# A change to a kernel

A Trainium2 kernel in Tile. Each change is traced through the code before it is run; then its result is given, and at the end why.

## The inputs

From the reference program:

~~~python
D_MODEL = 1024
BATCH = 1
SEQ = 1024
DEPTH = 1
DEC_BATCH = 8
DEC_SEQ = 8
PAST_LEN = 8192
PAGE_SIZE = 128
MIX_WIDTH = D_MODEL
A_GROUPS = 4
A_WIDTH = MIX_WIDTH // 2
A_CH = A_WIDTH // A_GROUPS
CHUNK = 128
R_HEADS = 4
R_WIDTH = MIX_WIDTH - A_WIDTH
R_DK = R_WIDTH // R_HEADS
R_DV = R_WIDTH // R_HEADS
RET_CHUNK = 128
ROPE_BASE = 10000.0
IN_WIDTH = 2 * A_WIDTH + 4 * R_WIDTH
N_MEM = 256
CA_HEADS = 4
CA_DH = D_MODEL // CA_HEADS
PEER_HEADS = 8
PEER_KEYS = 128
PEER_EXPERTS = PEER_KEYS * PEER_KEYS
PEER_TOPK = 16
PEER_DKEY = 256
PEER_DHALF = PEER_DKEY // 2
PEER_BLOCK = 128
ALPHA = (2 * DEPTH) ** 0.25
BETA = (8 * DEPTH) ** -0.25
LN_EPS = 1e-5
kernel_name = 'hybrid_gmlp_retention_peer_step'
_first_inputs = setup_inputs
_narrow_inputs = setup_inputs
~~~

The reference program's inputs, by name, type and shape:

~~~text
x_prompt: float32 [1, 1024, 1024]
x_sample: float32 [8, 8, 1024]
mem_prompt: float32 [1, 256, 1024]
cache_mem_k: float32 [1, 8, 256, 4, 256]
cache_mem_v: float32 [1, 8, 256, 4, 256]
state_ret: float32 [1, 8, 4, 128, 128]
w_in: float32 [1, 1024, 3072]
w_s: float32 [1, 4, 128, 128]
b_s: float32 [1, 4, 128]
gate_ln_g: float32 [1, 4, 128]
gate_ln_b: float32 [1, 4, 128]
ret_gn_g: float32 [1, 4, 128]
ret_gn_b: float32 [1, 4, 128]
w_o: float32 [1, 1024, 1024]
ln1_g: float32 [1, 1024]
ln1_b: float32 [1, 1024]
ca_wq: float32 [1, 1024, 1024]
ca_wk: float32 [1, 1024, 1024]
ca_wv: float32 [1, 1024, 1024]
ca_wo: float32 [1, 1024, 1024]
ln2_g: float32 [1, 1024]
ln2_b: float32 [1, 1024]
peer_wq: float32 [1, 1024, 2048]
peer_subkeys: float32 [1, 8, 2, 128, 128]
peer_u: float32 [1, 16384, 1024]
peer_v: float32 [1, 16384, 1024]
ln3_g: float32 [1, 1024]
ln3_b: float32 [1, 1024]
~~~

## The kernel

This version passes the check below.

~~~python
from contextlib import ExitStack
import numpy as np
import concourse.bass as bass
import concourse.tile as tile
from concourse import mybir
from concourse._compat import with_exitstack
F32 = mybir.dt.float32
F32R = mybir.dt.float32r
I32 = mybir.dt.int32
U32 = mybir.dt.uint32
AF = mybir.ActivationFunctionType
ALU = mybir.AluOpType
AX = mybir.AxisListType
D = 1024
NT = 8
SMP = 8
KB = 8
QK = 2
ALPHA = 2.0 ** 0.25
EPS = 1e-5
GAM = [1.0 - 2.0 ** (-5.0 - h) for h in range(4)]
BATCHES = [[0], [1, 2], [3, 8], [4, 5], [6, 7]]
NWB = 5
NG = 6
LAG = 3
NFL = 5
GT = [0, 1, 2, 3, 8]
DT = [4, 5, 6, 7]
FB = 2
COST_G = 2.2
NEG = -3.0e38
def rows(t):
    return 64 if t == SMP else 128
C_OFF = {}
def _consts():
    f = np.float32
    i = np.arange(128, dtype=np.float64)
    cols = []
    off = [0]
    def put(name, a):
        a = np.asarray(a, np.float64).astype(f)
        full = np.zeros((128, int(np.prod(a.shape[1:]))), f)
        full[: a.shape[0]] = a.reshape(a.shape[0], -1)
        C_OFF[name] = (off[0], full.shape[1])
        off[0] += full.shape[1]
        cols.append(full)
    put("ident", np.eye(128))
    inv = (f(1.0) / (f(10000.0) ** (np.arange(64, dtype=f) / f(64)))).astype(f)
    pos = np.zeros((9, 128), f)
    for t in range(8):
        pos[t] = np.arange(128) + 128 * t
    pos[8] = 8192 + np.arange(128) % 8
    ang = (pos[:, :, None] * inv[None, None, :]).astype(f)
    global ROT
    ROT = np.ascontiguousarray(np.stack([np.cos(ang), np.sin(ang)], 2).reshape(9, 128, 128).astype(f))
    g = np.array(GAM)
    s = i[:64] % 8
    bb = i[:64] // 8
    put("qd", np.stack([g[None] ** (i[:, None] + 1), np.pad(g[None] ** (s[:, None] + 1), ((0, 64), (0, 0)))], 1))
    put("kd", np.stack([g[None] ** (127 - i[:, None]), np.pad(g[None] ** (7 - s[:, None]), ((0, 64), (0, 0)))], 1))
    m = (i[None, :] >= i[:, None])[:, None, :] * g[None, :, None] ** (-(i[:, None, None] + 1))
    put("mask", m)
    ms = ((s[None, :] >= s[:, None]) & (bb[None, :] == bb[:, None]))[:, None, :] * g[None, :, None] ** (-(s[:, None, None] + 1))
    put("mask_s", ms)
    put("tri", (i[None, :] >= i[:, None]) * 1.0)
    put("tri_s", ((s[None, :] >= s[:, None]) & (bb[None, :] == bb[:, None])) * 1.0)
    put("bm", (bb[:, None] == np.arange(8)[None]) * 1.0)
    put("iota", np.tile(np.arange(128.0)[None], (128, 1)))
    put("i16", np.tile(np.arange(16.0)[None], (128, 1)))
    return np.concatenate(cols, 1)
CONST = _consts()
class Weights:
    def __init__(self, nc, pool, seq, src):
        self.nc, self.pool, self.seq, self.src = nc, pool, seq, src
        self.tiles = {}
        self.loaded = 0
        self.done = 0
        self.load()
    def load(self):
        while self.loaded < len(self.seq) and self.loaded < self.done + NWB:
            name, c, q = self.seq[self.loaded]
            w = self.pool.tile([128, QK, 512], F32, name="w", tag="w", bufs=NWB)
            self.nc.sync.dma_start(w, self.src[name][c, q])
            self.tiles[self.loaded] = w
            self.loaded += 1
    def mm(self, i, p, lT, last):
        for k in range(KB):
            u = (KB // QK) * i + k // QK
            self.nc.tensor.matmul(p, lhsT=lT(k), rhs=self.tiles[u][:, k % QK, :], start=k == 0, stop=k == KB - 1)
            if last and k % QK == QK - 1:
                del self.tiles[u]
                self.done += 1
                self.load()
@with_exitstack
def body(ctx: ExitStack, tc: tile.TileContext, a):
    nc = tc.nc
    pg = ctx.enter_context(tc.tile_pool(name="pg", bufs=1))
    pc = ctx.enter_context(tc.tile_pool(name="pc", bufs=1, space=bass.MemoryType.PSUM))
    dr = ctx.enter_context(tc.tile_pool(name="dr", bufs=1, space=bass.MemoryType.DRAM))
    ctx.enter_context(tc.manual_schedule())
    fctx = ExitStack()
    sb = fctx.enter_context(tc.tile_pool(name="sb", bufs=1))
    ps = fctx.enter_context(tc.tile_pool(name="ps", bufs=1, space=bass.MemoryType.PSUM))
    def T(shape, tag, bufs=1, dt=F32):
        return sb.tile(shape, dt, name=tag, tag=tag, bufs=bufs)
    def TG(shape, tag, bufs=1, dt=F32):
        return pg.tile(shape, dt, name=tag, tag=tag, bufs=bufs)
    def MM():
        return ps.tile([128, 512], F32, name="mm", tag="mm", bufs=3)
    def SM():
        return ps.tile([128, 512], F32, name="sm", tag="sm", bufs=3)
    def bc(ap1d, n, P=128):
        return bass.AP(tensor=ap1d.tensor, offset=ap1d.offset, ap=[[0, P], [1, n]])
    cst = TG([128, CONST.shape[1]], "cst")
    nc.scalar.dma_start(cst, a["const"])
    def C(name, P=128):
        o, n = C_OFF[name]
        return cst[:P, o:o + n]
    ident = C("ident")
    i16 = C("i16")
    iota = C("iota")
    gsc = dr.tile([16, 128, 128, 32], F32, name="gsc")
    x2Td = {t: dr.tile([128, 8, 128], F32, name=f"x2T{t}") for t in DT}
    qdv = C("qd").rearrange("p (t h) -> p t h", t=2)
    kdv = C("kd").rearrange("p (t h) -> p t h", t=2)
    maskv = C("mask").rearrange("p (h i) -> p h i", h=4)
    maskv_s = C("mask_s").rearrange("p (h i) -> p h i", h=4)
    seq = []
    plan = []
    for bi, batch in enumerate(BATCHES):
        for name, n in (("w_in", 6), ("wk", 2), ("wv", 2), ("w_o", 2), ("wq", 2), ("wo", 2), ("pq", 4)):
            if name in ("wk", "wv") and bi:
                continue
            for c in range(n):
                plan.append((bi, name, c))
                for q in range(KB // QK):
                    seq.append((name, c, q))
    wsT = T([128, 4, 128], "wsT")
    wsS = T([64, 4, 64], "wsS")
    bsT = T([128, 4], "bsT")
    bsS = T([64, 4], "bsS")
    memkT = T([128, 8, 256], "memkT")
    memv = T([128, 2, 1024], "memv")
    S = T([128, 4, 128], "S")
    gl = T([128, 4, 512], "gl")
    diag = None
    mhalf = TG([128, 1], "mhalf")
    nc.vector.memset(mhalf, -0.5)
    def load_small():
        nc.scalar.dma_start(wsT, a["wsT"])
        nc.scalar.dma_start(wsS, a["wsS"])
        nc.scalar.dma_start(bsT, a["bsT"])
        nc.scalar.dma_start(bsS, a["bsS"])
        for j, n in enumerate(("gate_ln_g", "gate_ln_b", "ret_gn_g", "ret_gn_b")):
            nc.scalar.dma_start(gl[:, j, :], bc(a[n], 512))
        nc.vector.tensor_tensor(wsT, wsT, C("tri").unsqueeze(1).to_broadcast([128, 4, 128]), op=ALU.mult)
        nc.vector.tensor_tensor(wsS, wsS, C("tri_s", 64).unsqueeze(1).to_broadcast([64, 4, 64]), op=ALU.mult)
        nc.vector.memset(S, 0.0)
    done = {}
    st = {}
    def stats(src, P, n, tag):
        b = TG([128, 2, 6], "bn_" + tag, 2)
        w = min(n, 512)
        for j in range(n // w):
            nc.vector.bn_stats(b[:P, j, :], src[:, j * w:(j + 1) * w])
        mv = TG([128, 4], "mv_" + tag, 3)
        nc.vector.bn_aggr(mv[:P, 0:2], b[:P, :n // w, :].rearrange("p a b -> p (a b)"))
        nc.vector.tensor_scalar(mv[:P, 2:3], mv[:P, 1:2], EPS, None, op0=ALU.add)
        nc.gpsimd.tensor_tensor(mv[:P, 2:3], mv[:P, 2:3], mhalf[:P], op=ALU.pow)
        nc.vector.scalar_tensor_tensor(mv[:P, 3:4], mv[:P, 0:1], -1.0, mv[:P, 2:3], op0=ALU.mult, op1=ALU.mult)
        return mv
    def norm(out, src, mv, P):
        nc.scalar.activation(out, src, AF.Identity, bias=mv[:P, 3:4], scale=mv[:P, 2:3])
    def transposes(src, P, n):
        p = SM()
        for j in range(n):
            nc.tensor.transpose(p[:, j * P:(j + 1) * P], src[:P, j * 128:(j + 1) * 128], ident[:P, :P])
        return p
    def post_gate(t, c, p):
        P = rows(t)
        uv = T([128, 512], "g1", 3)
        nc.scalar.activation(uv[:P], p[:P], AF.Gelu_apprx_tanh)
        van = uv[:, 256:512]
        for j in range(2):
            g = 2 * c + j
            mv = stats(uv[:P, 256 + j * 128:384 + j * 128], P, 128, "g")
            norm(van[:P, j * 128:(j + 1) * 128], uv[:P, 256 + j * 128:384 + j * 128], mv, P)
        nc.vector.tensor_mul(van[:P], van[:P], gl[:P, 0, c * 256:(c + 1) * 256])
        nc.vector.tensor_add(van[:P], van[:P], gl[:P, 1, c * 256:(c + 1) * 256])
        if t == SMP:
            nc.scalar.dma_start(a["gv_out"][:, c * 256:(c + 1) * 256], van[:64])
        yield
        m = SM()
        w, b = (wsS, bsS) if t == SMP else (wsT, bsT)
        for j in range(2):
            g = 2 * c + j
            nc.tensor.matmul(m[:P, j * 128:(j + 1) * 128], lhsT=w[:, g, :], rhs=van[:P, j * 128:(j + 1) * 128],
                             start=True, stop=True)
        for j in range(2):
            g = 2 * c + j
            nc.vector.scalar_tensor_tensor(st["cat", t][:P, g * 128:(g + 1) * 128], m[:P, j * 128:(j + 1) * 128],
                                           b[:, g:g + 1], uv[:P, j * 128:(j + 1) * 128], op0=ALU.add, op1=ALU.mult)
        yield
    def post_ret(t, h, p):
        P = rows(t)
        smp = t == SMP
        kind = int(smp)
        r = T([128, 5, 128], "ret", 3)
        q, k, v, sg, kd = (r[:P, j, :] for j in range(5))
        nc.scalar.activation(v, p[:P, 256:384], AF.Copy)
        th = T([128, 128], "th", 2)
        nc.scalar.activation(th[:P], p[:P, 384:512], AF.Tanh, scale=0.5)
        co, si = st["rot", t][:P, 0:64], st["rot", t][:P, 64:128]
        tm = T([128, 2, 2, 64], "rt", 1)
        for j, dst, sc in ((0, q, qdv[:P, kind, h:h + 1]), (1, k, 128.0 ** -0.5)):
            x1 = p[:P, j * 128:j * 128 + 64]
            x2 = p[:P, j * 128 + 64:j * 128 + 128]
            stt = nc.vector.scalar_tensor_tensor
            stt(tm[:P, j, 0, :], x2, sc, si, op0=ALU.mult, op1=ALU.mult)
            stt(tm[:P, j, 1, :], x1, sc, si, op0=ALU.mult, op1=ALU.mult)
            stt(dst[:, 0:64], x1, sc, co, op0=ALU.mult, op1=ALU.mult)
            stt(dst[:, 64:128], x2, sc, co, op0=ALU.mult, op1=ALU.mult)
            nc.vector.tensor_sub(dst[:, 0:64], dst[:, 0:64], tm[:P, j, 0, :])
            nc.vector.tensor_add(dst[:, 64:128], dst[:, 64:128], tm[:P, j, 1, :])
        nc.vector.scalar_tensor_tensor(sg, th[:P], 1.0, p[:P, 384:512], op0=ALU.add, op1=ALU.mult)
        nc.scalar.activation(kd, k, AF.Copy, scale=kdv[:P, kind, h:h + 1])
        yield
        tp = SM()
        nc.tensor.transpose(tp[:, 0:P], q, ident[:P, :P])
        nc.tensor.transpose(tp[:, 128:128 + P], k, ident[:P, :P])
        qk = T([128, 2, 128], "g2", 3)
        nc.scalar.activation(qk[:, :, :P], tp[:, :256].rearrange("p (a b) -> p a b", a=2)[:, :, :P], AF.Copy)
        if smp:
            big = T([128, 4096], "big")
            S8, vm, sn = (big[:, j * 1024:(j + 1) * 1024].rearrange("p (b e) -> p b e", b=8) for j in range(3))
            dg = big[:, 3072:3648]
            nc.vector.memset(dg, 0.0)
            nc.sync.dma_start(S8, a["state"].rearrange("(b h) p e -> h p b e", h=4)[h])
            nc.vector.tensor_copy(dg.rearrange("p (b x) -> p b x", x=72)[:, :, 0:8],
                                  tp[:, :64].rearrange("p (b x) -> p b x", x=8))
            nc.vector.tensor_tensor(vm[:64], v.unsqueeze(1).to_broadcast([64, 8, 128]),
                                    C("bm", 64).unsqueeze(2).to_broadcast([64, 8, 128]), op=ALU.mult)
        yield
        ip = SM()
        nc.tensor.matmul(ip[:P, :P], lhsT=qk[:, 1, :P], rhs=qk[:, 0, :P], start=True, stop=True)
        im = T([128, 128], "im", 2)
        nc.vector.tensor_mul(im[:P, :P], ip[:P, :P], (maskv_s if smp else maskv)[:P, h, :])
        yield
        op = SM()
        nc.tensor.matmul(op[:P, :128], lhsT=im[:P, :P], rhs=v, start=True, stop=False)
        if smp:
            for b in range(8):
                nc.tensor.matmul(op[:P, :128], lhsT=dg[:, b * 64:b * 64 + 64], rhs=S8[:, b, :],
                                 start=False, stop=b == 7)
            for j in range(2):
                kv = SM()
                nc.tensor.matmul(kv, lhsT=kd, rhs=vm[:64, 4 * j:4 * j + 4, :].rearrange("p a b -> p (a b)"),
                                 start=True, stop=True)
                nc.vector.scalar_tensor_tensor(sn[:, 4 * j:4 * j + 4, :].rearrange("p a b -> p (a b)"),
                                               S8[:, 4 * j:4 * j + 4, :].rearrange("p a b -> p (a b)"), GAM[h] ** 8, kv,
                                               op0=ALU.mult, op1=ALU.add)
            nc.scalar.dma_start(a["rs_out"].rearrange("(b h) p e -> h p b e", h=4)[h], sn)
        else:
            nc.tensor.matmul(op[:P, :128], lhsT=qk[:, 0, :], rhs=S[:, h, :], start=False, stop=True)
            kv = SM()
            nc.tensor.matmul(kv[:, :128], lhsT=kd, rhs=v, start=True, stop=True)
            nc.vector.scalar_tensor_tensor(S[:, h, :], S[:, h, :], GAM[h] ** 128, kv[:, :128], op0=ALU.mult,
                                           op1=ALU.add)
            if t == NT - 1:
                nc.scalar.dma_start(a["rp_out"][h], S[:, h, :])
        mv = stats(op[:P, :128], P, 128, "r")
        on = T([128, 128], "on", 2)
        norm(on[:P], op[:P, :128], mv, P)
        nc.vector.tensor_mul(on[:P], on[:P], gl[:P, 2, h * 128:(h + 1) * 128])
        nc.vector.tensor_add(on[:P], on[:P], gl[:P, 3, h * 128:(h + 1) * 128])
        nc.vector.scalar_tensor_tensor(st["cat", t][:P, 512 + h * 128:640 + h * 128], sg, 0.5, on[:P], op0=ALU.mult,
                                       op1=ALU.mult)
        yield
    def to_aT(src, t, key):
        P = rows(t)
        aT = T([128, 8, 128], "aT", 3)
        st[key, t] = aT
        for j in range(2):
            p = transposes(src[:, j * 512:(j + 1) * 512], P, 4)
            dst = aT[:, 4 * j:4 * j + 4, :P]
            nc.scalar.activation(dst, p[:, :4 * P].rearrange("p (a b) -> p a b", a=4), AF.Copy)
    def post_cat(t):
        to_aT(st.pop(("cat", t)), t, "catT")
        yield
    def xslice(t):
        return a["xs"] if t == SMP else a["xp"][t * 128:(t + 1) * 128, :]
    def post_res(t, c, p, key, res, which):
        P = rows(t)
        if c == 0:
            if res is None:
                x = T([128, 1024], "nat", 4)
                nc.sync.dma_start(x[:P], xslice(t))
                st["res", t] = x
            else:
                st["res", t] = st.pop((res, t))
            st["pre", t] = T([128, 1024], "nat", 4)
        pre = st["pre", t]
        nc.vector.scalar_tensor_tensor(pre[:P, c * 512:(c + 1) * 512], st["res", t][:P, c * 512:(c + 1) * 512], ALPHA,
                                       p[:P], op0=ALU.mult, op1=ALU.add)
        if c == 0:
            yield
            return
        del st["res", t], st["pre", t]
        mv = stats(pre[:P], P, 1024, "l")
        norm(pre[:P], pre[:P], mv, P)
        g = st["ln", which]
        nc.vector.tensor_mul(pre[:P], pre[:P], g[:P, 0, :])
        nc.vector.tensor_add(pre[:P], pre[:P], g[:P, 1, :])
        if key == "x2":
            x2 = dr.tile([P, 1024], F32, name=f"x2d{t}")
            nc.sync.dma_start(x2, pre[:P])
            done["x2", t] = x2
        else:
            st[key, t] = pre
        yield
        to_aT(pre[:P], t, key + "T")
        if key == "x2" and t in DT:
            nc.sync.dma_start(x2Td[t], st["x2T", t])
        yield
    def load_ln(which):
        g = T([128, 2, 1024], "lng", 1)
        for j, n in enumerate("gb"):
            nc.sync.dma_start(g[:, j, :], bc(a[f"ln{which}_{n}"], 1024))
        st["ln", which] = g
    def softmax(sc, P):
        mx = T([128, 4], "mx", 2)
        nc.vector.tensor_reduce(mx[:P, 0:2], sc[:P].rearrange("p (h m) -> p h m", h=2), axis=AX.X, op=ALU.max,
                                negate=True)
        p = T([128, 512], "g3", 3)
        for j in range(2):
            nc.scalar.activation(p[:P, j * 256:(j + 1) * 256], sc[:P, j * 256:(j + 1) * 256], AF.Exp,
                                 bias=mx[:P, j:j + 1], accum_out=mx[:P, 2 + j:3 + j])
        nc.vector.reciprocal(mx[:P, 2:4], mx[:P, 2:4])
        for j in range(2):
            nc.vector.tensor_scalar(p[:P, j * 256:(j + 1) * 256], p[:P, j * 256:(j + 1) * 256], mx[:P, 2 + j:3 + j], None,
                                    op0=ALU.mult)
        return p
    def post_att(t, c, p):
        P = rows(t)
        qc = T([128, 512], "g1", 3)
        nc.scalar.activation(qc[:P], p[:P], AF.Copy, scale=1.0 / 16.0)
        yield
        tp = transposes(qc[:P], P, 4)
        qT = T([128, 4, 128], "g2", 3)
        nc.scalar.activation(qT, tp.rearrange("p (a b) -> p a b", a=4), AF.Copy)
        yield
        sc = SM()
        for j in range(4):
            nc.tensor.matmul(sc[:, (j // 2) * 256:(j // 2 + 1) * 256], lhsT=qT[:, j, :], rhs=memkT[:, 4 * c + j, :],
                             start=j % 2 == 0, stop=j % 2 == 1)
        pr = softmax(sc, P)
        yield
        tp = transposes(pr[:P], P, 4)
        pT = T([128, 4, 128], "g4", 2)
        nc.scalar.activation(pT, tp.rearrange("p (a b) -> p a b", a=4), AF.Copy)
        if c == 0:
            st["caT", t] = T([128, 8, 128], "aT", 3)
        yield
        cp = SM()
        for d in range(4):
            for mb in range(2):
                nc.tensor.matmul(cp[:, d * 128:(d + 1) * 128],
                                 lhsT=memv[:, mb, c * 512 + d * 128:c * 512 + (d + 1) * 128],
                                 rhs=pT[:, (d // 2) * 2 + mb, :], start=mb == 0, stop=mb == 1)
        nc.scalar.activation(st["caT", t][:, 4 * c:4 * c + 4, :P], cp[:, :4 * P].rearrange("p (a b) -> p a b", a=4),
                             AF.Copy)
        yield
    def post_att_s(c, p):
        t = SMP
        big = T([128, 4096], "big")
        ring = [big[:, j * 512:(j + 1) * 512].rearrange("p (a b) -> p a b", a=2) for j in range(5)]
        dg = big[:, 2560:3712].rearrange("p (d x) -> p d x", d=2)
        nc.vector.memset(dg, 0.0)
        dgv = dg.rearrange("p d (b x) -> p d b x", x=72)[:, :, :, 0:8]
        qc = T([128, 512], "g1", 3)
        nc.scalar.activation(qc[:64], p[:64], AF.Copy, scale=1.0 / 16.0)
        if c == 0:
            st["caT", t] = T([128, 8, 128], "aT", 3)
        tp = transposes(qc[:64], 64, 4)
        qT = T([128, 4, 128], "g2", 3)
        nc.scalar.activation(qT[:, :, :64], tp[:, :256].rearrange("p (a b) -> p a b", a=4), AF.Copy)
        sc = SM()
        for h in range(2):
            nc.vector.tensor_copy(dgv, qT[:, 2 * h:2 * h + 2, :64].rearrange("p d (b x) -> p d b x", x=8))
            for b in range(8):
                kb = ring[(8 * h + b) % 5]
                nc.sync.dma_start(kb, a["ckT"][b, 2 * c + h])
                for j in range(2):
                    nc.tensor.matmul(sc[:64, h * 256:(h + 1) * 256], lhsT=dg[:, j, b * 64:b * 64 + 64], rhs=kb[:, j, :],
                                     start=b == 0 and j == 0, stop=b == 7 and j == 1)
        pr = softmax(sc, 64)
        tp = transposes(pr[:64], 64, 4)
        pT = T([128, 4, 128], "g4", 2)
        nc.scalar.activation(pT[:, :, :64], tp[:, :256].rearrange("p (a b) -> p a b", a=4), AF.Copy)
        cp = SM()
        for h in range(2):
            nc.vector.tensor_copy(dgv, pT[:, 2 * h:2 * h + 2, :64].rearrange("p d (b x) -> p d b x", x=8))
            for b in range(8):
                vb = ring[(16 + 8 * h + b) % 5]
                nc.sync.dma_start(vb, a["cv"][b].rearrange("(mb p) d -> p mb d", p=128)[:, :, c * 512 + h * 256:c * 512 + h * 256 + 256])
                for mb in range(2):
                    nc.tensor.matmul(cp[:64, h * 256:(h + 1) * 256], lhsT=dg[:, mb, b * 64:b * 64 + 64], rhs=vb[:, mb, :],
                                     start=b == 0 and mb == 0, stop=b == 7 and mb == 1)
        ca = T([128, 512], "g1", 3)
        nc.scalar.activation(ca[:64], cp[:64], AF.Copy)
        cp = transposes(ca[:64], 64, 4)
        nc.scalar.activation(st["caT", t][:, 4 * c:4 * c + 4, :64], cp[:, :256].rearrange("p (a b) -> p a b", a=4), AF.Copy)
        yield
    def post_peer(t, c, p, sub):
        P = rows(t)
        dn = t in DT
        if c == 0:
            st["eid", t] = T([128, 2, 128], "eid", 2)
            if dn:
                done["gw", t] = T([128, 128], "gwd", 2)
            else:
                done["gw", t] = TG([128, 128], "gw", NFL)
                done["ix", t] = TG([128, 128], "ix", NFL, I32)
                done["ixT", t] = TG([128, 128], "ixT", NFL, I32)
        q = T([128, 512], "g1", 3)
        nc.scalar.activation(q[:P], p[:P], AF.Copy)
        yield
        tp = transposes(q[:P], P, 4)
        qT = T([128, 4, 128], "g2", 3)
        nc.scalar.activation(qT[:, :, :P], tp[:, :4 * P].rearrange("p (a b) -> p a b", a=4), AF.Copy)
        yield
        sp = SM()
        for j in range(4):
            nc.tensor.matmul(sp[:P, j * 128:(j + 1) * 128], lhsT=qT[:, j, :P], rhs=sub[:, j, :], start=True,
                             stop=True)
        s = T([128, 512], "g3", 3)
        nc.scalar.activation(s[:P], sp[:P], AF.Copy)
        yield
        sv = T([128, 4, 16], "sv", 2)
        si = T([128, 4, 16], "si", 2, U32)
        for j in range(4):
            x = s[:P, j * 128:(j + 1) * 128]
            nc.vector.max(sv[:P, j, 0:8], x)
            nc.vector.max_index(si[:P, j, 0:8], sv[:P, j, 0:8], x)
            nc.vector.match_replace(x, sv[:P, j, 0:8], x, NEG)
            nc.vector.max(sv[:P, j, 8:16], x)
            nc.vector.max_index(si[:P, j, 8:16], sv[:P, j, 8:16], x)
            if j == 1:
                yield
        sif = T([128, 4, 16], "sif", 2)
        nc.vector.tensor_copy(sif[:P], si[:P])
        yield
        cd = T([128, 2, 256], "g4", 2)
        svv = sv[:P].rearrange("p (h c) e -> p h c e", c=2)
        for j in range(2):
            nc.vector.tensor_tensor(cd[:P, j].rearrange("p (x y) -> p x y", x=16),
                                    svv[:, j, 0, :].unsqueeze(2).to_broadcast([P, 16, 16]),
                                    svv[:, j, 1, :].unsqueeze(1).to_broadcast([P, 16, 16]), op=ALU.add)
        fv = T([128, 2, 16], "fv", 2)
        fi = T([128, 2, 16], "fi", 2, U32)
        for j in range(2):
            x = cd[:P, j]
            nc.vector.max(fv[:P, j, 0:8], x)
            nc.vector.max_index(fi[:P, j, 0:8], fv[:P, j, 0:8], x)
            nc.vector.match_replace(x, fv[:P, j, 0:8], x, NEG)
            nc.vector.max(fv[:P, j, 8:16], x)
            nc.vector.max_index(fi[:P, j, 8:16], fv[:P, j, 8:16], x)
        yield
        ab = T([128, 2, 2, 16], "ab", 2, U32)
        nc.vector.tensor_scalar(ab[:P, 0], fi[:P], 4, None, op0=ALU.logical_shift_right)
        nc.vector.tensor_scalar(ab[:P, 1], fi[:P], 15, None, op0=ALU.bitwise_and)
        abf = T([128, 2, 2, 16], "abf", 2)
        nc.vector.tensor_copy(abf[:P], ab[:P])
        ij = T([128, 2, 2, 16], "ij", 2)
        siv = sif[:P].rearrange("p (h c) e -> p c h e", c=2)
        for w in range(2):
            oh = T([128, 2, 16, 16], "oh", 1)
            nc.vector.tensor_tensor(oh[:P].rearrange("p h e x -> p (h e) x"),
                                    abf[:P, w].rearrange("p h e -> p (h e)").unsqueeze(2).to_broadcast([P, 32, 16]),
                                    i16[:P].unsqueeze(1).to_broadcast([P, 32, 16]), op=ALU.is_equal)
            for j in range(2):
                nc.vector.tensor_tensor(oh[:P, j], oh[:P, j], siv[:, w, j, :].unsqueeze(1).to_broadcast([P, 16, 16]),
                                        op=ALU.mult)
            nc.vector.tensor_reduce(ij[:P, w], oh[:P], axis=AX.X, op=ALU.add)
        eid = st["eid", t]
        if dn:
            nc.vector.tensor_copy(eid[:, :, c * 32:(c + 1) * 32].rearrange("p c (h e) -> p c h e", h=2), ij)
        else:
            nc.vector.scalar_tensor_tensor(eid[:P, 0, c * 32:(c + 1) * 32].rearrange("p (h e) -> p h e", h=2), ij[:P, 0],
                                           128.0, ij[:P, 1], op0=ALU.mult, op1=ALU.add)
            nc.vector.tensor_copy(done["ix", t][:P, c * 32:(c + 1) * 32], eid[:P, 0, c * 32:(c + 1) * 32])
        gw = done["gw", t]
        sm = T([128, 4], "smx", 2)
        nc.vector.tensor_scalar(sm[:P, 0:2], fv[:P, :, 0], -1.0, None, op0=ALU.mult)
        for j in range(2):
            nc.scalar.activation(gw[:P, c * 32 + j * 16:c * 32 + j * 16 + 16], fv[:P, j, :], AF.Exp, bias=sm[:P, j:j + 1],
                                 accum_out=sm[:P, 2 + j:3 + j])
        nc.vector.reciprocal(sm[:P, 2:4], sm[:P, 2:4])
        for j in range(2):
            nc.vector.tensor_scalar(gw[:P, c * 32 + j * 16:c * 32 + j * 16 + 16],
                                    gw[:P, c * 32 + j * 16:c * 32 + j * 16 + 16], sm[:P, 2 + j:3 + j], None, op0=ALU.mult)
        done["u", t, c] = True
        yield
        if c == 3 and dn:
            tp = SM()
            for j, src in enumerate((eid[:, 0, :], eid[:, 1, :], gw)):
                nc.tensor.transpose(tp[:, j * 128:(j + 1) * 128], src, ident)
            kt = T([128, 3, 128], "kt", 2)
            nc.scalar.activation(kt, tp[:, :384].rearrange("p (a b) -> p a b", a=3), AF.Copy)
            yield
            n = DT.index(t)
            while st.get("gsl"):
                yield
            st["gsl"] = True
            for q in range(4):
                gs = T([128, 128, 32], "big")
                for tt in range(0, 32, 4):
                    g4 = SM()
                    for r in range(4):
                        tok = q * 32 + tt + r
                        oh = T([128, 2, 128], "ohd", 4)
                        nc.vector.tensor_scalar(oh[:, 0, :], iota, kt[:, 1, tok:tok + 1], None, op0=ALU.is_equal)
                        nc.vector.tensor_scalar(oh[:, 1, :], iota, kt[:, 0, tok:tok + 1], kt[:, 2, tok:tok + 1],
                                                op0=ALU.is_equal, op1=ALU.mult)
                        nc.tensor.matmul(g4[:, r * 128:(r + 1) * 128], lhsT=oh[:, 0, :], rhs=oh[:, 1, :], start=True,
                                         stop=True)
                    nc.scalar.activation(gs[:, :, tt:tt + 4].rearrange("p i t -> p t i"),
                                         g4.rearrange("p (t i) -> p t i", t=4), AF.Copy)
                    if tt % 8 == 4:
                        yield
                nc.sync.dma_start(gsc[4 * n + q], gs)
            st["gsl"] = False
        elif c == 3:
            tp = SM()
            nc.tensor.transpose(tp[:, :P], eid[:P, 0, :], ident[:P, :P])
            nc.vector.tensor_copy(done["ixT", t][:, :P], tp[:, :P])
            done["v", t] = True
        yield
    active = []
    def add(t, g):
        active.append((t, g))
        step_all()
    def step_all():
        for e in list(active):
            try:
                next(e[1])
            except StopIteration:
                active.remove(e)
    def drain(t):
        while any(e[0] == t for e in active):
            step_all()
    def post_mem(which, c, mb, p):
        mk = T([128, 512], "g1", 3)
        nc.scalar.activation(mk, p, AF.Copy)
        nc.scalar.dma_start(a["mk_out" if which == "wk" else "mv_out"][mb * 128:(mb + 1) * 128, c * 512:(c + 1) * 512], mk)
        if which == "wv":
            nc.vector.tensor_copy(memv[:, mb, c * 512:(c + 1) * 512], mk)
            yield
            return
        yield
        tp = transposes(mk, 128, 4)
        nc.vector.tensor_copy(memkT[:, 4 * c:4 * c + 4, mb * 128:(mb + 1) * 128], tp.rearrange("p (a b) -> p a b", a=4))
        yield
    W = Weights(nc, sb, seq, a)
    def front():
        memT = T([128, 2, 8, 128], "big")
        for i, (bi, name, c) in enumerate(plan):
            batch = BATCHES[bi]
            if name == "w_in" and c == 0:
                while fin[0] + NFL < sum(1 for x in GT if x <= batch[-1]):
                    yield None
                for t in batch:
                    P = rows(t)
                    aT = T([128, 8, 128], "aT", 3)
                    nc.sync.dma_start(aT[:, :, :P], a["xsT"] if t == SMP else a["xpT"][t])
                    st["xT", t] = aT
                    st["cat", t] = T([128, 1024], "nat", 4)
                    st["rot", t] = T([128, 128], "rot", 3)
                    nc.scalar.dma_start(st["rot", t], a["rot"][t])
                if bi == 0:
                    load_small()
                    nc.sync.dma_start(memT, a["memT"].rearrange("m p k t -> p m k t"))
            if name == "pq":
                sub = T([128, 4, 128], "sub", 2)
                nc.sync.dma_start(sub, a["subT"][:, 4 * c:4 * c + 4, :])
            if name == "w_o" and c == 0:
                load_ln(1)
            if name == "wo" and c == 0:
                load_ln(2)
            if name in ("wk", "wv"):
                for mb in range(2):
                    p = MM()
                    W.mm(i, p, lambda k: memT[:, mb, k, :], mb == 1)
                    add("m", post_mem(name, c, mb, p))
                    yield 7.5
                continue
            if name == "wq" and c == 0:
                drain("m")
            for t in batch:
                P = rows(t)
                if c == 0:
                    if name == "w_o":
                        drain(t)
                        add(t, post_cat(t))
                    drain(t)
                key = {"w_in": "xT", "w_o": "catT", "wq": "x1T", "wo": "caT", "pq": "x2T"}[name]
                lT = st[key, t]
                p = MM()
                W.mm(i, p[:P], lambda k: lT[:, k, :P], t == batch[-1])
                if c == {"w_in": 5, "w_o": 1, "wq": 1, "wo": 1, "pq": 3}[name]:
                    del st[key, t]
                if name == "w_in":
                    add(t, post_gate(t, c, p) if c < 2 else post_ret(t, c - 2, p))
                elif name == "w_o":
                    add(t, post_res(t, c, p, "x1", None, 1))
                elif name == "wq":
                    add(t, post_att_s(c, p) if t == SMP else post_att(t, c, p))
                elif name == "wo":
                    add(t, post_res(t, c, p, "x2", "x1", 2))
                else:
                    add(t, post_peer(t, c, p, sub))
                yield 9.0
        while active:
            step_all()
            yield 3.0
    fin = [0]
    jobs = []
    for t in GT:
        P = rows(t)
        for k in range(128):
            jobs.append(("u", t, k))
        for r in range(32):
            for c in range(P // 32):
                jobs.append(("v", t, c * 32 + r))
    def finish(y, t, lg, lb):
        P = rows(t)
        mv = stats(y[:P], P, 1024, "y")
        norm(y[:P], y[:P], mv, P)
        nc.vector.tensor_mul(y[:P], y[:P], lg[:P])
        nc.vector.tensor_add(y[:P], y[:P], lb[:P])
        nc.scalar.dma_start(a["ys_out"] if t == SMP else a["yp_out"][t * 128:(t + 1) * 128, :], y[:P])
    def dense():
        ctx2 = ctx.enter_context(ExitStack())
        pd = ctx2.enter_context(tc.tile_pool(name="pd", bufs=1))
        pp = ctx2.enter_context(tc.tile_pool(name="pp", bufs=1, space=bass.MemoryType.PSUM))
        def TD(shape, tag, bufs=1, dt=F32):
            return pd.tile(shape, dt, name=tag, tag=tag, bufs=bufs)
        def split(hi, lo, raw):
            nc.scalar.activation(hi, raw, AF.Copy)
            nc.vector.tensor_tensor(lo, raw, hi.bitcast(F32), op=ALU.subtract)
        nd = len(DT)
        NB = 128
        xh = TD([128, 8, nd * 128], "xh", 1, F32R)
        xl = TD([128, 8, nd * 128], "xl", 1, F32R)
        raw, Uw, Vw, Gb = {}, {}, {}, {}
        NR = 2
        def load_u(i):
            if i < NB:
                raw["u", i] = TD([128, 8, 128], "ur", NR)
                nc.sync.dma_start(raw["u", i], a["Ud"][i])
        def load_v(i):
            if i < NB:
                raw["v", i] = TD([128, 1024], "vr", NR)
                nc.sync.dma_start(raw["v", i], a["V"][i * 128:(i + 1) * 128, :])
        def load_g(q):
            if q < NB // 4:
                Gb[q] = TD([128, 16, 4, 32], "G", 2)
                nc.sync.dma_start(Gb[q].rearrange("p g i t -> p g (i t)"),
                                  gsc[:, :, 4 * q:4 * q + 4, :].rearrange("g p i t -> p g (i t)"))
        def split_u(i):
            if i < NB:
                h, l = TD([128, 8, 128], "uh", 2, F32R), TD([128, 8, 128], "ul", 2, F32R)
                split(h, l, raw.pop(("u", i)))
                Uw[i] = (h, l)
                load_u(i + NR)
        def split_v(i):
            if i < NB:
                h, l = TD([128, 1024], "vh", FB + 1, F32R), TD([128, 1024], "vl", FB + 1, F32R)
                split(h, l, raw.pop(("v", i)))
                Vw[i] = (h, l)
                load_v(i + NR)
        lg, lb = TD([128, 1024], "lg"), TD([128, 1024], "lb")
        nc.sync.dma_start(lg, bc(a["ln3_g"], 1024))
        nc.sync.dma_start(lb, bc(a["ln3_b"], 1024))
        acc = []
        for n, t in enumerate(DT):
            r = TD([128, 1024], "vr", NR)
            r3 = r.rearrange("p (k t) -> p k t", k=8)
            nc.sync.dma_start(r3, x2Td[t])
            split(xh[:, :, n * 128:(n + 1) * 128], xl[:, :, n * 128:(n + 1) * 128], r3)
            y = TD([128, 1024], "acc", nd)
            nc.sync.dma_start(y, done["x2", t])
            acc.append(y)
        for i in range(NR):
            load_u(i)
            load_v(i)
        load_g(0)
        load_g(1)
        split_u(0)
        split_u(1)
        A = {}
        def do_h(i):
            h, l = Uw.pop(i)
            p = pp.tile([128, nd * 128], F32, name="h", tag="h", bufs=2)
            for k in range(8):
                for j, (w, x) in enumerate(((h, xh), (h, xl), (l, xh))):
                    nc.tensor.matmul(p, lhsT=w[:, k, :], rhs=x[:, k, :], start=k == 0 and j == 0, stop=k == 7 and j == 2)
            ga = TD([128, nd * 128], "ga", 2)
            nc.scalar.activation(ga, p, AF.Gelu_apprx_tanh)
            nc.vector.tensor_tensor(ga.rearrange("p (g t) -> p g t", t=32), ga.rearrange("p (g t) -> p g t", t=32),
                                    Gb[i // 4][:, :, i % 4, :], op=ALU.mult)
            ah, al = TD([128, nd * 128], "ah", 2 * FB, F32R), TD([128, nd * 128], "al", 2 * FB, F32R)
            split(ah, al, ga)
            A[i] = (ah, al)
            if i % 4 == 3:
                del Gb[i // 4]
                load_g(i // 4 + 2)
        for i in range(FB):
            do_h(i)
            split_u(i + 2)
            split_v(i)
            yield 5.5
        for f in range(NB // FB):
            for i in range((f + 1) * FB, (f + 2) * FB):
                if i < NB:
                    do_h(i)
                    split_u(i + 2)
                    yield 5.5
            for n, t in enumerate(DT):
                o = [pp.tile([128, 512], F32, name="o", tag="o", bufs=4) for _ in range(2)]
                for b in range(FB):
                    i = f * FB + b
                    for ia, iv in ((0, 0), (0, 1), (1, 0)):
                        for j in range(2):
                            nc.tensor.matmul(o[j], lhsT=A[i][ia][:, n * 128:(n + 1) * 128],
                                             rhs=Vw[i][iv][:, j * 512:(j + 1) * 512],
                                             start=b == 0 and ia + iv == 0, stop=b == FB - 1 and ia == 1)
                for j in range(2):
                    y = acc[n][:, j * 512:(j + 1) * 512]
                    nc.vector.scalar_tensor_tensor(y, y, ALPHA if f == 0 else 1.0, o[j], op0=ALU.mult, op1=ALU.add)
                if f == NB // FB - 1:
                    finish(acc[n], t, lg, lb)
                if n == nd - 1:
                    for b in range(FB):
                        del A[f * FB + b], Vw[f * FB + b]
                        split_v((f + 1) * FB + b)
                yield 2.8
    def main():
        yield from front()
        fctx.close()
        yield from dense()
    def gathers():
        Z = TG([128, 16, 64], "Z")
        nc.vector.memset(Z, 0.0)
        bufs = {}
        x2s = {}
        hd = {}
        comb = {}
        wT = {}
        fl = {}
        def use(m):
            kind, t, i = jobs[m]
            P = rows(t)
            g = bufs.pop(m)
            if kind == "u":
                if i == 0:
                    hd[t] = TG([128, 128], "hd", 1)
                nc.vector.tensor_tensor_reduce(out=g[:P], in0=g[:P], in1=x2s[t][:P], scale=1.0, scalar=0.0, op0=ALU.mult,
                                               op1=ALU.add, accum_out=hd[t][:P, i:i + 1])
                if i == 127:
                    nc.scalar.activation(hd[t][:P], hd[t][:P], AF.Gelu_apprx_tanh)
                    nc.vector.tensor_mul(hd[t][:P], hd[t][:P], done["gw", t][:P])
                    tp = pc.tile([128, 512], F32, name="cb", tag="cb", bufs=2)
                    nc.tensor.transpose(tp[:, :P], hd[t][:P], ident[:P, :P])
                    wT[t] = TG([128, 128], "wT", 1)
                    nc.vector.tensor_copy(wT[t][:, :P], tp[:, :P])
            else:
                c, r = i // 32, i % 32
                if i == 0:
                    comb[t] = [pc.tile([128, 512], F32, name="cb", tag="cb", bufs=2) for _ in range(2)]
                z = (r % 4) * 4
                if c == 0:
                    nc.vector.tensor_copy(Z[:, z:z + P // 32, 31], wT[t][:, :P].rearrange("p (c r) -> p r c", r=32)[:, r, :])
                for n in range(2):
                    nc.tensor.matmul(comb[t][n][32 * c:32 * c + 32, :], lhsT=Z[:, z + c, 31 - r:63 - r], rhs=g[:, n * 512:(n + 1) * 512],
                                     start=r == 0, stop=r == 31, tile_position=(0, 32 * c))
                if i == P - 16:
                    fl[t] = TG([128, 1024], "fy")
                    nc.sync.dma_start(fl[t][:P], done["x2", t])
                if i == P - 1:
                    fin[0] += 1
                    y = fl.pop(t)
                    lg, lb = TG([128, 1024], "gbuf", NG), TG([128, 1024], "gbuf", NG)
                    nc.sync.dma_start(lg, bc(a["ln3_g"], 1024))
                    nc.sync.dma_start(lb, bc(a["ln3_b"], 1024))
                    for n in range(2):
                        nc.vector.scalar_tensor_tensor(y[:P, n * 512:(n + 1) * 512], y[:P, n * 512:(n + 1) * 512], ALPHA,
                                                       comb[t][n][:P], op0=ALU.mult, op1=ALU.add)
                    finish(y, t, lg, lb)
        for m in range(len(jobs) + LAG):
            if m < len(jobs):
                kind, t, i = jobs[m]
                P = rows(t)
                need = ("u", t, i // 32) if kind == "u" else ("v", t)
                while need not in done:
                    yield None
                if kind == "u" and i == 0:
                    x2s[t] = TG([128, 1024], "x2g", 1)
                    nc.sync.dma_start(x2s[t][:P], done["x2", t])
                g = TG([128, 1024], "gbuf", NG)
                bufs[m] = g
                if kind == "u":
                    nc.gpsimd.indirect_dma_start(out=g[:P], out_offset=None, in_=a["U"],
                                                 in_offset=bass.IndirectOffsetOnAxis(ap=done["ix", t][:P, i:i + 1], axis=0))
                else:
                    nc.gpsimd.indirect_dma_start(out=g, out_offset=None, in_=a["V"],
                                                 in_offset=bass.IndirectOffsetOnAxis(ap=done["ixT", t][:, i:i + 1], axis=0))
            if m >= LAG:
                use(m - LAG)
            yield COST_G
    clocks = {"f": 0.0, "g": 0.0}
    gens = {"f": main(), "g": gathers()}
    while gens:
        n = min(gens, key=lambda s: clocks[s])
        try:
            d = next(gens[n])
        except StopIteration:
            del gens[n]
            continue
        if d is None:
            clocks[n] = max([clocks[o] for o in gens if o != n]) + 1e-3
        else:
            clocks[n] += d
def _w(w, n):
    w = w.reshape(KB // QK, QK, 128, n, 512)
    return np.ascontiguousarray(w.transpose(3, 0, 2, 1, 4))
def kernel(**inp):
    import concourse.bacc as _bacc
    import concourse.tile as _tile
    from concourse.bass_utils import run_bass_kernel_spmd as _run
    x = {k: np.asarray(v) for k, v in inp.items()}
    w_in = x["w_in"][0]
    A = np.arange(1024).reshape(2, 4, 128)
    R = np.arange(1024, 3072).reshape(4, 4, 128)
    cols = np.concatenate([np.concatenate([A[0, 2 * c], A[0, 2 * c + 1], A[1, 2 * c], A[1, 2 * c + 1]]) for c in range(2)]
                          + [R[:, h].reshape(-1) for h in range(4)])
    ins = {
        "const": CONST,
        "rot": ROT,
        "xp": x["x_prompt"][0],
        "xs": x["x_sample"].reshape(64, D),
        "xpT": x["x_prompt"][0].reshape(8, 128, 8, 128).transpose(0, 3, 2, 1),
        "xsT": x["x_sample"].reshape(64, 8, 128).transpose(2, 1, 0),
        "memT": x["mem_prompt"][0].reshape(2, 128, 8, 128).transpose(0, 3, 2, 1),
        "ckT": x["cache_mem_k"][0].reshape(8, 256, 4, 2, 128).transpose(0, 2, 4, 3, 1),
        "cv": x["cache_mem_v"][0].reshape(8, 256, D),
        "state": x["state_ret"][0].reshape(32, 128, 128),
        "w_in": _w(w_in[:, cols], 6),
        "wsT": x["w_s"][0].transpose(2, 0, 1),
        "wsS": np.tile(x["w_s"][0][:, :8, :8], (1, 8, 8)).transpose(2, 0, 1),
        "bsT": x["b_s"][0].T,
        "bsS": np.tile(x["b_s"][0][:, :8], (1, 8)).T,
        "subT": x["peer_subkeys"][0].reshape(16, 128, 128).transpose(2, 0, 1),
        "U": x["peer_u"][0],
        "V": x["peer_v"][0],
        "Ud": x["peer_u"][0].reshape(128, 128, 8, 128).transpose(0, 3, 2, 1),
    }
    for n in ("gate_ln_g", "gate_ln_b", "ret_gn_g", "ret_gn_b", "ln1_g", "ln1_b", "ln2_g", "ln2_b", "ln3_g", "ln3_b"):
        ins[n] = x[n].reshape(-1)
    for n, s, k in (("w_o", "w_o", 2), ("wq", "ca_wq", 2), ("wk", "ca_wk", 2), ("wv", "ca_wv", 2), ("wo", "ca_wo", 2),
                    ("pq", "peer_wq", 4)):
        ins[n] = _w(x[s][0], k)
    outs = {"yp_out": (1024, D), "ys_out": (64, D), "mk_out": (256, D), "mv_out": (256, D), "rp_out": (4, 128, 128),
            "rs_out": (32, 128, 128), "gv_out": (64, 512)}
    nc = _bacc.Bacc("TRN2", target_bir_lowering=False, num_devices=1)
    arrays, args = {}, {}
    for n, v in ins.items():
        v = np.ascontiguousarray(v)
        arrays[f"in_{n}_dram"] = v
        args[n] = nc.dram_tensor(f"in_{n}_dram", v.shape, mybir.dt.from_np(v.dtype), kind="ExternalInput").ap()
    for n, s in outs.items():
        args[n] = nc.dram_tensor(f"{n}_dram", s, F32, kind="ExternalOutput").ap()
    with _tile.TileContext(nc) as tc:
        body(tc, args)
    r = _run(nc, [arrays], core_ids=[0]).results[0]
    g = {n: r[f"{n}_dram"] for n in outs}
    return (g["yp_out"].reshape(1, 1024, D), g["ys_out"].reshape(8, 8, D), g["mk_out"].reshape(1, 1, 256, 4, 256),
            g["mv_out"].reshape(1, 1, 256, 4, 256), g["rp_out"].reshape(1, 1, 4, 128, 128),
            g["rs_out"].reshape(1, 8, 4, 128, 128), g["gv_out"].reshape(1, 8, 8, 4, 128))
~~~

## The check

Each version is built for the chip and then run in the instruction-level simulator with its race detector on. The run must end, and the outputs must be finite and agree with the reference within bounds. A version can fail by a data race, a semaphore race, a deadlock, NaN or inf, wrong values, a read of memory that it has not written, or a refusal by the build. The simulator fills memory that was never written with NaN and refuses most reads of bytes that still belong to an earlier tile. Tile gives a tile its slot at its first write; tiles of one tag take their slots in the order in which the code first writes them, while other ready work may be reordered; a deadlock over slots is found when the kernel is built.

## Change 1, to the kernel above

~~~diff
--- before.py
+++ after.py
@@ -91,6 +91,8 @@
                 del self.tiles[u]
                 self.done += 1
                 self.load()
+            if k % 2:
+                yield 2.2
 @with_exitstack
 def body(ctx: ExitStack, tc: tile.TileContext, a):
     nc = tc.nc
@@ -590,9 +592,9 @@
             if name in ("wk", "wv"):
                 for mb in range(2):
                     p = MM()
-                    W.mm(i, p, lambda k: memT[:, mb, k, :], mb == 1)
+                    yield from W.mm(i, p, lambda k: memT[:, mb, k, :], mb == 1)
                     add("m", post_mem(name, c, mb, p))
-                    yield 7.5
+                    yield 1.0
                 continue
             if name == "wq" and c == 0:
                 drain("m")
@@ -606,7 +608,7 @@
                 key = {"w_in": "xT", "w_o": "catT", "wq": "x1T", "wo": "caT", "pq": "x2T"}[name]
                 lT = st[key, t]
                 p = MM()
-                W.mm(i, p[:P], lambda k: lT[:, k, :P], t == batch[-1])
+                yield from W.mm(i, p[:P], lambda k: lT[:, k, :P], t == batch[-1])
                 if c == {"w_in": 5, "w_o": 1, "wq": 1, "wo": 1, "pq": 3}[name]:
                     del st[key, t]
                 if name == "w_in":
@@ -619,19 +621,20 @@
                     add(t, post_res(t, c, p, "x2", "x1", 2))
                 else:
                     add(t, post_peer(t, c, p, sub))
-                yield 9.0
+                yield 1.5
         while active:
             step_all()
             yield 3.0
     fin = [0]
     jobs = []
-    for t in GT:
-        P = rows(t)
-        for k in range(128):
-            jobs.append(("u", t, k))
-        for r in range(32):
-            for c in range(P // 32):
-                jobs.append(("v", t, c * 32 + r))
+    vj = []
+    for t in GT + [None]:
+        uj = [("u", t, k) for k in range(128)] if t is not None else []
+        n = max(len(uj), len(vj))
+        for i in range(n):
+            for src in (uj, vj):
+                jobs += src[i * len(src) // n:(i + 1) * len(src) // n]
+        vj = [("v", t, c * 32 + r) for r in range(32) for c in range(rows(t) // 32)] if t is not None else []
     def finish(y, t, lg, lb):
         P = rows(t)
         mv = stats(y[:P], P, 1024, "y")
@@ -705,6 +708,8 @@
             for k in range(8):
                 for j, (w, x) in enumerate(((h, xh), (h, xl), (l, xh))):
                     nc.tensor.matmul(p, lhsT=w[:, k, :], rhs=x[:, k, :], start=k == 0 and j == 0, stop=k == 7 and j == 2)
+                if k % 2 and k < 7:
+                    yield 1.35
             ga = TD([128, nd * 128], "ga", 2)
             nc.scalar.activation(ga, p, AF.Gelu_apprx_tanh)
             nc.vector.tensor_tensor(ga.rearrange("p (g t) -> p g t", t=32), ga.rearrange("p (g t) -> p g t", t=32),
@@ -716,16 +721,16 @@
                 del Gb[i // 4]
                 load_g(i // 4 + 2)
         for i in range(FB):
-            do_h(i)
+            yield from do_h(i)
             split_u(i + 2)
             split_v(i)
-            yield 5.5
+            yield 1.35
         for f in range(NB // FB):
             for i in range((f + 1) * FB, (f + 2) * FB):
                 if i < NB:
-                    do_h(i)
+                    yield from do_h(i)
                     split_u(i + 2)
-                    yield 5.5
+                    yield 1.35
             for n, t in enumerate(DT):
                 o = [pp.tile([128, 512], F32, name="o", tag="o", bufs=4) for _ in range(2)]
                 for b in range(FB):
@@ -735,6 +740,8 @@
                             nc.tensor.matmul(o[j], lhsT=A[i][ia][:, n * 128:(n + 1) * 128],
                                              rhs=Vw[i][iv][:, j * 512:(j + 1) * 512],
                                              start=b == 0 and ia + iv == 0, stop=b == FB - 1 and ia == 1)
+                    if b < FB - 1:
+                        yield 1.4
                 for j in range(2):
                     y = acc[n][:, j * 512:(j + 1) * 512]
                     nc.vector.scalar_tensor_tensor(y, y, ALPHA if f == 0 else 1.0, o[j], op0=ALU.mult, op1=ALU.add)
@@ -744,7 +751,7 @@
                     for b in range(FB):
                         del A[f * FB + b], Vw[f * FB + b]
                         split_v((f + 1) * FB + b)
-                yield 2.8
+                yield 1.4
     def main():
         yield from front()
         fctx.close()
@@ -764,19 +771,19 @@
             g = bufs.pop(m)
             if kind == "u":
                 if i == 0:
-                    hd[t] = TG([128, 128], "hd", 1)
+                    hd[t] = TG([128, 128], "hd", 2)
                 nc.vector.tensor_tensor_reduce(out=g[:P], in0=g[:P], in1=x2s[t][:P], scale=1.0, scalar=0.0, op0=ALU.mult,
                                                op1=ALU.add, accum_out=hd[t][:P, i:i + 1])
                 if i == 127:
                     nc.scalar.activation(hd[t][:P], hd[t][:P], AF.Gelu_apprx_tanh)
                     nc.vector.tensor_mul(hd[t][:P], hd[t][:P], done["gw", t][:P])
+            else:
+                c, r = i // 32, i % 32
+                if i == 0:
                     tp = pc.tile([128, 512], F32, name="cb", tag="cb", bufs=2)
                     nc.tensor.transpose(tp[:, :P], hd[t][:P], ident[:P, :P])
                     wT[t] = TG([128, 128], "wT", 1)
                     nc.vector.tensor_copy(wT[t][:, :P], tp[:, :P])
-            else:
-                c, r = i // 32, i % 32
-                if i == 0:
                     comb[t] = [pc.tile([128, 512], F32, name="cb", tag="cb", bufs=2) for _ in range(2)]
                 z = (r % 4) * 4
                 if c == 0:
~~~

### Trace

1. Hunks in order.
   - `Weights.mm` becomes a generator with `yield 2.2` after each odd `k`.
   - Both calls in `front` become `yield from`. Their trailing costs become 1.0 and 1.5.
   - `jobs` now mixes the u jobs of tile t with the v jobs of the tile before it.
   - `do_h` yields 1.35 after k=1, 3, 5, and its callers use `yield from` plus 1.35.
   - The `o` loop yields 1.4 inside and 1.4 at the end.
   - Tag `hd` goes to 2 buffers.
   - The transpose of `hd` into `cb` and the write of `wT` move from u job 127 to v job 0.
   - `x2g` (1 buffer), `gbuf` (6), `cb` (2), `wT` (1) and `fy` (1) keep their counts.

2. Are the generators all driven? Every `W.mm` call and both `do_h` calls carry `yield from`. The lambdas read `mb`, `lT` and `P` while the enclosing loop is suspended, so they see unchanged values. Accumulation groups `mm`, `h` and `o` now stay open across yields. Gather matmuls write only `cb` tiles, and live tiles do not share a PSUM bank, so no `start` clears another group's bits.

3. Job list. For t=0, `vj` is empty and n=128, which gives u(0,0..127) at m=0..127. For t=1, n=128 and the pairs are u(1,i), v(0,·), m=128..383. For t=2, m=384..639. For t=3, m=640..895. For t=8, u is 128 jobs with v(3). The `None` pass gives 64 v jobs of tile 8: `uj` is empty, n=64, and the slices are whole. No job is lost or doubled.

4. `hd`, `wT`, `cb`. At use of u(1,0), `hd[1]` takes the second slot. The next use, v(0,0), transposes `hd[0]`, whose last column and Gelu came at u(0,127), one use earlier. `hd[2]` comes much later. `wT[1]` is written at v(1,0), after every v(0) copy. `tp` takes one `cb` slot, then two `comb` tiles follow, the second after `tp` is read. The earlier `comb` pair ended just before `finish`. These hold.

5. `gbuf`. With LAG=3, four gathers are live at most. In `finish`, three gathers plus `lg` and `lb` make five of six. This closes.

6. `x2g` has one slot. The line `x2s[t] = TG([128, 1024], "x2g", 1)` runs at issue of u(t,0), while uses trail by 3. At m=128 the DMA for `x2s[1]` is emitted, and u(0,125..127) still read `x2s[0]` at iterations 128, 129, 130. At m=384 and m=640 only one reader is left: m=638 is u(2,127), used at iteration 641. The old order had at least 64 v jobs in between. So the sync queue holds a DMA that must wait for a Vector instruction written after it.

7. Is that alone a deadlock? The passing kernel does a similar thing: for batch [0], `sub` of c=2 is loaded before post_peer of c=0 reaches its third step, which reads `sub` 0, with two buffers. There the needed weights were loaded ahead, so each queue can go in order. The question is whether, inside the window, a Vector instruction placed before the last reader needs a sync DMA placed after the blocked one. That depends on the clocks.

8. Front clock. One tile job costs 4·2.2+1.5=10.3, and one memory job costs 9.8. Batch 0 is 16·10.3+8·9.8=243.2. Each later batch is 32·10.3=329.6, so the ends are 572.8, 902.4, 1232.0, 1561.6.

9. Gather clock. `done["u",0,0]` is set in step 7 of post_peer c=0. Its steps fall at 210.8, 221.1, 231.4, 241.7, 252.0, 262.3, 272.6. So m=0 is at 272.601, and m at 272.601+2.2m. Tile 1's first part is done at 550.7, counting the extra step from the drain of tile 2, before m=128 at 554.2. No wait follows.

10. Window at m=128: 554.2 to 558.6. The front is inside `W.mm` of pq c=3, with matmuls on weights loaded earlier. Harmless. Window at m=384: 1117.4 to 1119.6. The front starts wo c=0 for tile 5 with a drain. There is no fresh sync load feeding Vector. Harmless.

11. Window at m=640: 1680.6 to 1682.8. After batch 4 the front loops `while active`, 3.0 each. Tile 6 c=3 stands at step 2, so iteration 6 makes `kt`. Iterations 7 to 22 give its sixteen yields, and 23 frees `gsl`. Tile 7 then yields in 23 to 38, makes its last yield in 39 and stops in 40. Tiles 4 and 5 freed `gsl` during batch 4, which has more than 40 steps with its drains. Forty iterations give 1561.6+120=1681.6, which lies inside the window.

12. At 1681.6 `fctx.close()` runs and `dense` emits its opening without a yield: `nc.sync.dma_start(lg, ...)`, `nc.sync.dma_start(r3, x2Td[t])`, then `split`, whose `nc.vector.tensor_tensor(lo, raw, ...)` needs that load. In queue order, sync holds [x2g DMA for tile 3, lg, lb, r3] and Vector holds [split subtract, ..., tensor_tensor_reduce of u(2,127)]. The x2g DMA waits for the reduce's release of the one slot. The reduce stands behind the subtract on Vector, a strict FIFO by the Trainium skill's PSUM page. The subtract waits for r3, which stands behind the x2g DMA, because a DMA's waits are held on the issuing sequencer. That is a cycle.

13. Could the scheduler break it? Ready work may be reordered, and the reduce could then be put ahead of the subtract. The kernel enters `tc.manual_schedule()`, whose handling is not printed. The name and the hand-costed clocks point to the written order being kept per engine. Under a stricter global order, step 6 fails already at m=128.

14. Remaining places. The `done` keys are unchanged. `fy` is loaded at v(P-16) and read at v(P-1). Dense prefetches run at least one block ahead, so the finer yields there add no short chain. The m=896 window falls in dense steady state, where raw loads are two blocks ahead.

15. Weighing. Values, PSUM groups and bounds hold on every path traced. The weak place is the single `x2g` slot rewritten ahead of its last reader, and the third such window encloses the dense opening. The forecast is a slot deadlock, found when the kernel is built. A pass remains possible if the scheduler moves the ready reduce forward.

Verdict before the run: it deadlocks (chance of passing: 34 in 100).

### Result

The version passed the check.

## Why change 1 passed

A near version deadlocked:

~~~text
DeadlockException: Deadlock detected!
Tile cb_8375 (needed by I-8376, InstMatmult from kernel.py::781) is waiting for a slot of tag 'cb' (without tag= or offset=, a tile's tag is its name) of pool 'pc' (bufs=2); all of that tag's slots are held by cb_3390, cb_3391.
If the tiles on a line above must be live at the same time, raise bufs= for their tag or give some of them another tag.
  line 890, in kernel: with _tile.TileContext(nc) as tc:
~~~

From that version to this one:

~~~diff
--- before.py
+++ after.py
@@ -772,5 +772,5 @@
             if kind == "u":
                 if i == 0:
-                    hd[t] = TG([128, 128], "hd", 1)
+                    hd[t] = TG([128, 128], "hd", 2)
                 nc.vector.tensor_tensor_reduce(out=g[:P], in0=g[:P], in1=x2s[t][:P], scale=1.0, scalar=0.0, op0=ALU.mult,
                                                op1=ALU.add, accum_out=hd[t][:P, i:i + 1])
@@ -778,11 +778,11 @@
                     nc.scalar.activation(hd[t][:P], hd[t][:P], AF.Gelu_apprx_tanh)
                     nc.vector.tensor_mul(hd[t][:P], hd[t][:P], done["gw", t][:P])
+            else:
+                c, r = i // 32, i % 32
+                if i == 0:
                     tp = pc.tile([128, 512], F32, name="cb", tag="cb", bufs=2)
                     nc.tensor.transpose(tp[:, :P], hd[t][:P], ident[:P, :P])
                     wT[t] = TG([128, 128], "wT", 1)
                     nc.vector.tensor_copy(wT[t][:, :P], tp[:, :P])
-            else:
-                c, r = i // 32, i % 32
-                if i == 0:
                     comb[t] = [pc.tile([128, 512], F32, name="cb", tag="cb", bufs=2) for _ in range(2)]
                 z = (r % 4) * 4
~~~

The easiest place to break is tag `cb`, which has two slots. The new job list puts u(1,127) at m=382 and v(0,127) at m=383. With the transpose under `if i == 127:`, `tp` is first written while both `comb[0]` tiles still await v(0,127) and the reads before `finish`. Those come later in the written order.

The near version's message shows this: the cb tile needed by a matmult waits while cb_3390 and cb_3391 hold the tag. By the hunk headers of the diff above, line 781 is `nc.tensor.transpose(tp[:, :P], hd[t][:P], ident[:P, :P])`. The message names no job, but u(1,127) is the first transpose written with both slots taken, so the pair is `comb[0]`.

In this version the transpose sits under v job `if i == 0:`. v(1,0) is m=385, after m=383 has finished tile 0. `tp` is read by `nc.vector.tensor_copy(wT[t][:, :P], tp[:, :P])` before the second `comb` tile needs its slot. The delay makes `hd[0]` outlive u(1,0) at m=128, because v(0,0) is m=129. `"hd", 2` covers that.

The deciding rule is that a slot goes over only after the last access of its holder, and that access must not stand behind the waiting write. It comes from the check's text, the code and the message.

On a chip. No chip run of this version is shown, and a pass in the simulator leaves that open.

The trace in hindsight. Step 9 went wrong: "Tile 1's first part is done at 550.7, counting the extra step from the drain of tile 2". That drain makes no step. Tile 2's `post_res` takes its second step in `drain(1)` at 490.4 and stops at tile 1's `add` at 499.2. The seventh step of `post_peer(1, 0)` is therefore at 499.2 + 61.8 = 561.0. `while need not in done:` holds m=128 until 561.001.

Then m=640 is at 561.001 + 512·2.2 = 1687.4 and its window ends at 1689.6. The dense opening at 1681.6 is written before the tile 3 `x2g` load, so the cycle of steps 11 and 12 does not exist. Between 1687.4 and 1689.6 dense writes only matmuls of `do_h(1)`, so no fresh sync load feeds Vector there. The windows of step 10 are 6.8 too early for the same reason: they run from 561.0 to 565.4 and from 1124.2 to 1126.4, where the front is in `W.mm` of pq c=3 and of wo c=0 for tile 5, so its finding of no harm stands.

Step 4 reached the real `cb` and `hd` orders, but put u(0,127) one use before v(0,0); it is two. Whether the scheduler could have broken such a cycle was not run.

To carry over. When two job streams are interleaved, check for each small tag that the old holder's last reader is written before the new tile's first write, or at least does not stand behind that waiting write, directly or through other queues. Where that depends on hand-costed clocks, recount every wait and drain before claiming a hit in a window of a few units.
